# A change to a kernel

A Trainium2 kernel in raw Bass. Each change is traced through the code before it is run; then its result is given, and at the end why.

## The inputs

From the reference program:

~~~python
D_MODEL = 1024
BATCH = 1
SEQ = 2048
DEPTH = 1
DEC_BATCH = 8
DEC_SEQ = 8
PAST_LEN = 4096
PAGE_SIZE = 128
HEAD_DIM = 64
ATTN_WIDTH = D_MODEL // 2
N_HEADS = ATTN_WIDTH // HEAD_DIM
N_KV_HEADS = 2
Q_PER_KV = N_HEADS // N_KV_HEADS
KV_WIDTH = N_KV_HEADS * HEAD_DIM
N_IDX_HEADS = 4
IDX_DIM = 64
TOPK_MAX = 256
Q_BLOCK = 128
ROPE_THETA = 10000.0
SSM_WIDTH = D_MODEL - ATTN_WIDTH
SSM_GROUP = 16
N_SSM_GROUPS = SSM_WIDTH // SSM_GROUP
SSM_STATE = 64
DT_MIN = 1e-3
DT_MAX = 1e-1
D_FF = 4 * D_MODEL
RMS_EPS = 1e-6
NEG = -1e30
OFF_Q = 0
OFF_K = OFF_Q + ATTN_WIDTH
OFF_V = OFF_K + KV_WIDTH
OFF_QI = OFF_V + KV_WIDTH
OFF_KI = OFF_QI + N_IDX_HEADS * IDX_DIM
OFF_WI = OFF_KI + IDX_DIM
OFF_U = OFF_WI + N_IDX_HEADS
IN_WIDTH = OFF_U + SSM_WIDTH
kernel_name = 'hymba_dsa_s5_decoder_step'
~~~

The reference program's inputs, by name, type and shape:

~~~text
x_prompt: float32 [1, 2048, 1024]
x_sample: float32 [8, 8, 1024]
cache_k: float32 [1, 320, 128, 2, 64]
cache_v: float32 [1, 320, 128, 2, 64]
cache_kidx: float32 [1, 320, 128, 64]
state_ssm_re: float32 [1, 8, 32, 64]
state_ssm_im: float32 [1, 8, 32, 64]
page_table: int32 [8, 32]
norm_mix_pre: float32 [1, 1024]
w_in: float32 [1, 1024, 1604]
lambda_re: float32 [1, 32, 64]
lambda_im: float32 [1, 32, 64]
log_dt: float32 [1, 32]
b_re: float32 [1, 32, 64, 16]
b_im: float32 [1, 32, 64, 16]
c_re: float32 [1, 32, 16, 64]
c_im: float32 [1, 32, 16, 64]
d_skip: float32 [1, 512]
w_glu: float32 [1, 512, 512]
b_glu: float32 [1, 512]
w_out: float32 [1, 1024, 1024]
norm_mix_post: float32 [1, 1024]
norm_ffn_pre: float32 [1, 1024]
w_up: float32 [1, 1024, 4096]
w_down: float32 [1, 4096, 1024]
norm_ffn_post: float32 [1, 1024]
~~~

## The kernel

This version passes the check below. Parts that the changes do not touch are left out, as marked.

~~~python
from contextlib import ExitStack
import numpy as np
import concourse.bass as bass
from concourse import mybir
from concourse.alu_op_type import AluOpType as ALU
ACT = mybir.ActivationFunctionType
AX = mybir.AxisListType
F32 = mybir.dt.float32
F32R = mybir.dt.float32r
I32 = mybir.dt.int32
BF16 = mybir.dt.bfloat16
I8 = mybir.dt.int8
P = 128
D = 1024
KD = D // P
SEQ = 2048
NPT = SEQ // P
NT = NPT + 1
NTOK = NT * P
DECB, DECT = 8, 8
NS = DECB * DECT
# ... lines 22 to 24 left out
HD = 64
# ... lines 26 to 37 left out
EPS = 1e-6
NEG = -1e30
def inverse_root(dve, y, mean, root, tmp, step, done):
    dve.reciprocal(y, root).then_inc(step, 1)
    dve.wait_ge(step, done + 1)
    dve.tensor_tensor(tmp, y, y, ALU.mult).then_inc(step, 1)
    dve.wait_ge(step, done + 2)
    dve.tensor_tensor(tmp, tmp, mean, ALU.mult).then_inc(step, 1)
    dve.wait_ge(step, done + 3)
    dve.tensor_scalar(tmp, tmp, -0.5, 1.5, ALU.mult, ALU.add).then_inc(step, 1)
    dve.wait_ge(step, done + 4)
    return dve.tensor_tensor(y, y, tmp, ALU.mult)
def project_inputs(nc, A, ident, out_ok, stored):
    with ExitStack() as ctx:
        sb = lambda n, s, d=F32: ctx.enter_context(nc.sbuf_tensor(n + "_sb1", s, d))
        sem = lambda n: ctx.enter_context(nc.semaphore(n))
        R = {n: sb(n, s) for n, s in (("kiT", [P, NTOK]), ("V", [P, NT, P]), ("wi", [P, NT, NIH]))}
# ... lines 55 to 64 left out
        ssum = sb("ssum", [P, NT])
# ... lines 66 to 69 left out
        newton = newton_s[:]
# ... lines 71 to 87 left out
        sum_ok, rs_mid, rs_ok = sem("sum_ok"), sem("rs_mid"), sem("rs_ok")
        mean_ok, root_ok = sem("mean_ok"), sem("root_ok")
# ... lines 90 to 96 left out
        with nc.Block() as block:
# ... lines 98 to 125 left out
            def _(sp):
# ... lines 127 to 155 left out
            def _(act):
# ... lines 157 to 166 left out
                def evacuate(t):
# ... lines 168 to 174 left out
                    for j, (a, b) in enumerate(BANKS):
                        act.wait_ge(proj_ok, 4 * t + j + 1)
                        act.activation(pr[:, t % 2, a:b], pp[j][:, 0:b - a], ACT.Copy,
                                       scale=rstd[:, t:t + 1]).then_inc(pr_ok, 1)
# ... lines 179 to 203 left out
            def _(dve):
                def low_part(t):
# ... lines 206 to 208 left out
                    mean, root, y = mean_sq[:, t:t + 1], rms[:, t:t + 1], rstd[:, t:t + 1]
# ... lines 210 to 256 left out
            def _(pool):
# ... lines 258 to 275 left out
            def _(pe):
# ... lines 277 to 319 left out
        with nc.Block() as block:
            @block.gpsimd
            def _(pool):
                pool.sem_clear(range(min(s.num for s in spent), max(s.num for s in spent) + 1))
class Count:
# ... lines 325 to 329 left out
    def wait(self):
        self.eng.wait_ge(self.sem, self.n)
# ... lines 332 to 344 left out
def state_space(nc, A, ident, fin_st, keys_pool):
# ... lines 346 to 353 left out
    U8, W, Y, GL = 16, 40, 72, 104
    with ExitStack() as ctx:
        sb = lambda n, s, d=F32: ctx.enter_context(nc.sbuf_tensor(n + "_sb2", s, d))
        sem = lambda n: ctx.enter_context(nc.semaphore(n))
# ... lines 358 to 392 left out
        tab_ok, ur_ok, h_ok, y_st, z_ld = sem("tab_ok"), sem("ur_ok"), sem("h_ok"), sem("y_st"), sem("z_ld")
# ... lines 394 to 402 left out
        with nc.Block() as block:
# ... lines 404 to 411 left out
            def _(sp):
# ... lines 413 to 457 left out
            def _(pool):
# ... lines 459 to 462 left out
            def _(act):
# ... lines 464 to 499 left out
            def _(dve):
# ... lines 501 to 646 left out
            def _(pe):
# ... lines 648 to 676 left out
                pe.wait_ge(bank_free, W)
# ... lines 678 to 702 left out
        with nc.Block() as block:
            @block.gpsimd
            def _(pool):
                pool.sem_clear(range(min(s.num for s in spent), max(s.num for s in spent) + 1))
def blend(nc, A, ident):
    NG, NU, KQ = 4, DFF // P, 2
    ND = NU // KQ
    RING = 3
    nt = lambda g: 4 + (g == NG - 1)
# ... lines 712 to 739 left out
    PPC, NC, NK, NPAIR = KC // PAGE, PAST // KC, PAST + DECT, DECB // 2
# ... lines 741 to 744 left out
        for r in range(NPAIR):
            out += [(("SS", r, c), 1.5) for c in range(NC + 2)] + [(("SE", r), 3.0)]
            out += [(("SV", r, c), 1.5) for c in range(NC + 3)] + [(("SO", r, k), 1.0) for k in range(3)]
        return out
# ... lines 749 to 771 stand in the diff
        for u, c in main:
            out.append(u)
            a += c
            while i < len(side) and b + side[i][1] / 2 <= share * a / whole:
# ... lines 776 to 778 left out
        return out + [u for u, _ in side[i:]]
    samples = sample_units()
    cut = next(n for n, (u, _) in enumerate(samples) if u[0] == "SS")
    first = select_units(0)
    plan = [u for u, _ in first[:2]] + [("SQ",)] + [u for u, _ in first[2:12]]
    plan += merge(samples[1:cut], first[12:])
    plan += merge(samples[cut:], attend_units(0) + select_units(1)) + [("B",)]
    for g in range(NG - 1):
        units = feed_units(g)
        cut = next(n for n, (u, _) in enumerate(units) if u[0] == "U")
        end = next(n for n, (u, _) in enumerate(units) if u == ("D", g, ND - 2, 0))
        plan += merge(units[:cut], attend_units(g + 1))
        plan += merge(units[cut:end], select_units(g + 2) if g + 2 < NG else []) + [u for u, _ in units[end:]]
    plan += [u for u, _ in feed_units(NG - 1)] + [("Z",)]
    place = {u: n for n, u in enumerate(plan)}
# ... lines 794 to 800 stand in the diff
    feats_at = {u: [] for u in feed}
    for g in range(NG):
        if g == 0:
            splits_at["B",] += [("wo", 0, 0, k) for k in range(8)]
            feats_at["B",] += [(0, 0), (0, 1)]
        else:
            at = [("D", g - 1, ND - 2, 2), ("D", g - 1, ND - 2, 3), ("D", g - 1, ND - 1, 0), ("D", g - 1, ND - 1, 1)]
            for k in range(8):
                splits_at[at[k // 2]].append(("wo", g, 0, k))
            feats_at["D", g - 1, ND - 1, 2].append((g, 0))
            feats_at["D", g - 1, ND - 1, 3].append((g, 1))
        for i in range(2, nt(g)):
            feats_at["W", g, 0, i - 2].append((g, i))
        splits_at["W", g, 1, 0] += [("wo", g, 1, k) for k in range(8)]
        splits_at["W", g, 1, 1].append(("u", g, 0))
        splits_at["W", g, 1, 2].append(("u", g, 1))
        splits_at["U", g, 1].append(("u", g, 2))
        splits_at["U", g, 2].append(("u", g, 3))
        for m in range(ND - 2):
# ... lines 820 to 824 left out
        splits_at["D", g, ND - 2, 0].append(("d", g, NU - 2))
        splits_at["D", g, ND - 2, 1].append(("d", g, NU - 1))
    splits = [x for u in feed for x in splits_at[u]]
    split_no = {x: n + 1 for n, x in enumerate(splits)}
    feats = [x for u in feed for x in feats_at[u]]
    feat_no = {x: 2 * n for n, x in enumerate(feats)}
    def stream(g):
        out = [("u", g, j) for j in range(4)]
        for m in range(ND - 2):
            out += [("d", g, 2 * m), ("d", g, 2 * m + 1), ("u", g, 2 * m + 4), ("u", g, 2 * m + 5)]
        return out + [("d", g, c) for c in range(NU - 4, NU)]
    slot_of, turn_of, behind_of, loads_at = {}, {}, {}, {u: [] for u in feed}
    at_split = {x: u for u in feed for x in splits_at[u]}
    holder = {}
    for g in range(NG):
        for x in [("wo", g, h, k) for h in range(2) for k in range(8)] + stream(g):
# ... lines 841 to 847 left out
            where = max((feed.index(at_split[o]) for o in old), default=0)
            if x == ("u", g, 3):
                where = feed.index(("N", g, nt(g) - 1))
            loads_at[feed[where]].append(x)
            for s in mine:
                holder[s] = x
    bank_no, freed_by, n_free = {}, [], {"act": 0, "dve": 0}
    def fill(key, engine):
        bank_no[key] = len(freed_by)
# ... lines 857 to 863 stand in the diff
    for u in feed:
        if u[0] == "W":
            fill(u, "act")
        elif u[0] == "N":
# ... lines 868 to 870 left out
            for b in range(1 + (u[1] == NG - 1)):
                fill((*u, b), "act")
                n_hid += 1
                hid_no[*u, b] = n_hid
# ... lines 875 to 881 stand in the diff
                add_no[key] = n_add
            adds_of[u[1]] = n_add
    full_at = lambda key: bank_no[key] + 1
    nb = lambda g: 1 + (g == NG - 1)
    all_up = lambda g, j: full_at(("U", g, j, nb(g) - 1))
    all_down = lambda g, m: full_at(("D", g, m, 1, nt(g) - 1))
# ... lines 888 to 900 stand in the diff
        for t in ts:
            for h, u in pieces(t):
                n += 1
                piece_no[t, h, u] = n
# ... lines 905 to 932 left out
    m_d = nc.dram_tensor("m_d", (NPT, P, SEQ), BF16).ap()
    with ExitStack() as ctx:
# ... lines 935 to 938 left out
        R = {n: ctx.enter_context(nc.sbuf_tensor(n + "_sb", s, F32)) for n, s in (
# ... lines 940 to 943 left out
        at = [base]
# ... lines 945 to 949 left out
        X = [place_at(f"x_{n}", [P, KD, 512], F32R) for n in ("hi", "lo")]
        H = place_at("h", [P, 8 * 512], F32R)
        DN = place_at("dn", [P, 8 * 512], F32R)
        UP = place_at("up", [P, 4 * D], F32R)
# ... lines 954 to 957 left out
        gbuf = place_at("gbuf", [P, D])
        xs = place_at("xs", [P, D])
        assert at[0] <= base + MAIN
        ssum, mean, root, rs = (place_at(n, [P, n_stat]) for n in ("ssum", "mean", "root", "rs"))
        newton = place_at("newton", [P, 8])
        side = at[0] + (-at[0] % 64)
        at[0] = side
# ... lines 965 to 972 left out
        at[0] = side
# ... lines 974 to 984 left out
        at[0] = side
        XS = [place_at(f"xs_{n}", [P, KD, NS], F32R) for n in ("hi", "lo")]
# ... lines 987 to 992 left out
        at[0] = base
# ... lines 994 to 996 left out
        at[0] = base
# ... lines 998 to 1015 left out
        acc = lambda i: acc4[:, i, :] if i < 4 else accs[:]
# ... lines 1017 to 1030 left out
        g_pre = raw[:, 3, :]
        x_in = lambda i: (xs[:] if i % 2 else part[:].rearrange("p a n -> p (a n)"))
        f_in = xs[:].rearrange("p (s k q) -> p s k q", s=2, q=P)
        junk = hr[:].rearrange("p a n -> p (a n)")
# ... lines 1035 to 1038 left out
        def split_after(x):
            kind, g = x[0], x[1]
# ... lines 1041 to 1049 left out
        sem = lambda n: ctx.enter_context(nc.semaphore(n + "_b"))
# ... lines 1051 to 1056 left out
        raw_ld, wo_ld = [sem(f"raw_ld{i}_") for i in range(4)], [sem(f"wo_ld{i}_") for i in range(8)]
        hi_ok, lo_ok, ring_full, free_act, free_dve = (sem(x) for x in ("hi_ok", "lo_ok", "ring_full", "free_act", "free_dve"))
# ... lines 1059 to 1061 left out
        ss_ok, mean_ok, root_ok, rs_ok, newt = (sem(x) for x in ("ss_ok", "mean_ok", "root_ok", "rs_ok", "newt"))
        mixn_ok, res_ok, xn_ok, x_hi_ok, yn_ok, y_ok = (sem(x) for x in ("mixn_ok", "res_ok", "xn_ok", "x_hi_ok", "yn_ok", "y_ok"))
        x_ld, gp_ld, gb_ld, x2_ld = [sem("x_ld0_"), sem("x_ld1_")], sem("gp_ld"), sem("gb_ld"), sem("x2_ld")
        x2_st, y_st = [sem(f"x2_st{i}_") for i in range(5)], [sem(f"y_st{i}_") for i in range(5)]
# ... lines 1066 to 1072 left out
        spt_ld, ss_ld, kic_ld, kv_ld = sem("spt_ld"), sem("ss_ld"), [sem(f"kic_ld{i}_") for i in range(3)], [[sem(f"kv_ld{i}_{b}_") for i in range(SLOTS)] for b in range(2)]
# ... lines 1074 to 1079 left out
        wait = lambda eng, s, v: eng.wait_ge(s, v) if v > 0 else None
        def summed(eng, key):
            if sum_by[key] == "dve":
                eng.wait_ge(free_dve, freed_by[bank_no[key]][1])
            elif key[2] == 0:
                eng.wait_ge(free_act, freed_by[bank_no[key]][1])
            else:
                eng.wait_ge(add_pool, add_no[key])
# ... lines 1088 to 1115 left out
        with nc.Block() as block:
            @block.sync
            def _(sp):
                def load(x):
                    wait(sp, lo_ok, behind_of[x])
                    kind, g = x[0], x[1]
                    if kind == "wo":
                        src = A["w_out"][x[3], :, 512 * x[2]:512 * x[2] + 512]
                        sp.dma_start(raw_of(x), src).then_inc(wo_ld[slot_of[x]], 16)
                    else:
                        if x[2] == 3 and kind == "u":
                            sp.wait_ge(xn_ok, last_tile(g))
                        sp.dma_start(raw_of(x), A["w_up" if kind == "u" else "w_down"][x[2]]).then_inc(raw_ld[slot_of[x]], 16)
                def load_features(g, i):
                    t = tile0(g) + i
                    sp.wait_ge(aT_st[t % 2], 16 * (t // 2 + 1)) if t < NPT else sp.wait_ge(aT_st[1], 16 * (NPT // 2))
                    if i == 0:
                        wait(sp, res_ok, tile0(g))
                    for k, name in enumerate(("a_d", "so_d")):
                        wait(sp, f_lo, feat_no[g, i] + k - 1)
                        sp.dma_start(f_in[:, k], A[name][t]).then_inc(f_ld[k], 16)
                def load_x(g, i):
                    t = tile0(g) + i
                    if i == 0:
                        wait(sp, add_pool, adds_of[g - 1] if g else 0)
                    elif i == 1:
                        sp.wait_ge(f_lo, 2 * last_tile(g))
                    else:
                        sp.wait_ge(res_ok, t - 1)
                    sp.dma_start(x_in(i), A["x_all"][t * P:(t + 1) * P, :]).then_inc(x_ld[i % 2], 16)
                def feed_part(u):
                    kind, g = u[0], u[1] if len(u) > 1 else 0
                    if kind == "B":
# ... lines 1149 to 1151 left out
                    if kind == "B":
                        load_features(0, 0)
                    for f, i in feats_at[u]:
                        if i + 1 < nt(f):
                            load_features(f, i + 1)
                    if kind == "D" and (u[2], u[3]) == (ND - 2, 0) and g + 1 < NG:
                        load_features(g + 1, 0)
                    if kind == "W" and u[2:] == (1, 0):
                        wait(sp, yn_ok, tile0(g))
                        sp.dma_start(gbuf[:], A["g_post"]).then_inc(gb_ld, 16)
                        load_x(g, 0)
# ... lines 1163 to 1189 stand in the diff
                        sp.wait_ge(s_full, n_index[t])
                    sp.dma_start(qi[:, n % 2], A["qi_d"][t]).then_inc(qi_ld[n % 2], 16)
                n_index, seen = {}, []
                for ts in SELECT:
                    for t in ts:
                        seen.append(t)
                        n_index[t] = index_bank[seen[-3], NIH - 1, banks(seen[-3]) - 1] + 1 if len(seen) > 2 else 0
                def load_query(t, kv):
                    if t:
                        sp.wait_ge(sc_full, score_no[t - 1, QPK * kv + QPK - 1, banks(t - 1) - 1] + 1)
                    rows = slice(HD * kv, HD * kv + HD)
# ... lines 1201 to 1257 left out
                sp.dma_start(R["V"][:], A["V_d"][:, 0:NPT]).then_inc(kv_res, 16)
# ... lines 1259 to 1265 left out
                for u in plan:
                    if u[0] in SAMPLE:
                        sample_loads(sp, 0, u)
                        if u == ("SO", NPAIR - 1, 2):
                            sp.wait_ge(aTs_ok, 4 * NPAIR)
                            sp.dma_start(A["a_d"][NPT], aTs[:]).then_inc(aTs_st, 16)
# ... lines 1272 to 1283 left out
                    elif u[0] == "Z":
                        for i in range(5):
                            sp.wait_ge(y_st[i], 16 * (NG if i < 4 else 1))
# ... lines 1287 to 1289 left out
            def _(pe):
# ... lines 1291 to 1327 left out
                def go_down(g, m, r):
# ... lines 1329 to 1332 left out
                    for h, i in down_banks(g)[2 * r:2 * r + 2]:
                        x = bank(("D", g, m, h, i))
                        tok, col = (slice(i * P, (i + 1) * P) if i < 4 else slice(0, P)), slice(512 * h, 512 * h + 512)
# ... lines 1336 to 1401 left out
                def sample_index(c):
                    rows = slice(HD * (c % 2), HD * (c % 2) + HD)
                    if c <= NC:
# ... lines 1405 to 1409 left out
                        for k in range(2):
                            for b in range(4 * k, 4 * k + 4):
                                src = kic[rows, (c // 2) % 3, b, :] if c < NC else R["kiT"][rows, SEQ + b * DECT:SEQ + (b + 1) * DECT]
# ... lines 1413 to 1415 left out
                    if c:
# ... lines 1417 to 1420 left out
                        wait(pe, wt_ok, w)
# ... lines 1422 to 1424 left out
                def sample_scores(r, c):
# ... lines 1426 to 1437 left out
                    wait(pe, ss_free, n - 1)
# ... lines 1439 to 1488 left out
                for u in plan:
# ... lines 1490 to 1497 left out
                    elif u[0] == "W":
                        project_out(*u[1:])
                    elif u[0] == "N":
# ... lines 1501 to 1506 left out
            def _(act):
                def split(x):
                    s = slot_of[x]
                    act.wait_ge((wo_ld if x[0] == "wo" else raw_ld)[s], 16 * turn_of[x])
                    wait(act, ring_full, split_after(x))
                    if x[0] == "u" and x[2] < 2 and x[1]:
                        act.wait_ge(y_ok, tile0(x[1]))
                    act.activation(split_of(x)[0], raw_of(x), ACT.Copy).then_inc(hi_ok, 1)
                def feature(g, i):
                    wait(act, ring_full, all_down(g - 1, ND - 2 if i < 2 else ND - 1) if g else 0)
                    n = feat_no[g, i]
# ... lines 1518 to 1530 stand in the diff
                    kind = u[0]
                    if kind == "W":
                        g, h, i = u[1:]
                        act.wait_ge(ring_full, full_at(u))
                        wait(act, y_st[i], 16 * g if i < 4 else 0)
                        act.activation(acc(i)[:, 512 * h:512 * h + 512], ring[bank_no[u] % RING][:], ACT.Copy).then_inc(free_act, 1)
                    elif kind == "N":
                        g, i = u[1:]
                        for b in range(2):
                            act.wait_ge(ring_full, full_at((*u, b)))
                            x = ring[bank_no[*u, b] % RING][:].rearrange("p (a q) -> p a q", a=4)
                            dst = X[0][:, 4 * b:4 * b + 4, i * P:(i + 1) * P] if i < 4 else XS[0][:, 4 * b:4 * b + 4, :]
                            act.activation(dst, x[:, :, 0:P if i < 4 else NS], ACT.Copy).then_inc(x_hi_ok, 1)
                    elif kind == "U":
                        g, j = u[1:]
                        for b in range(nb(g)):
                            act.wait_ge(ring_full, full_at((*u, b)))
                            wait(act, h_lo_ok, hid_done(g, j - 2) if j >= 2 else hid_done(g - 1, NU - 1) if g else 0)
                            s, w = (hr, 512) if b == 0 else (hrs, NS)
                            act.activation(s[:, j % 2, :], ring[bank_no[*u, b] % RING][:, 0:w], ACT.Relu).then_inc(free_act, 1)
                    elif kind == "D":
                        g, m, r = u[1:]
                        for h, i in down_banks(g)[2 * r:2 * r + 2]:
                            key = ("D", g, m, h, i)
                            if sum_by[key] != "act":
                                continue
                            act.wait_ge(ring_full, full_at(key))
                            if m == 0:
                                dst = acc(i)[:, 512 * h:512 * h + 512]
                            else:
                                dst = part[:, add_no[key] % 2, :]
                                wait(act, add_pool, add_no[key] - 2)
                            act.activation(dst, ring[bank_no[key] % RING][:], ACT.Copy).then_inc(free_act, 1)
                def behind_late(u):
# ... lines 1565 to 1567 left out
                    for b in range(nb(g)):
                        act.wait_ge(sq_ok, hid_no[*u, b])
                        m = j // 2
                        wait(act, ring_full, all_down(g, m - 2) if m >= 2 else full_at(("W", g, 1, nt(g) - 1)))
                        s, w = (hr, 512) if b == 0 else (hrs, NS)
                        act.activation(hid(j, b)[0][:, 0:w], s[:, j % 2, :], ACT.Copy).then_inc(h_hi_ok, 1)
                def feed_part(u):
                    kind, g = u[0], u[1] if len(u) > 1 else 0
                    behind(before[u])
                    for x in splits_at[u]:
                        split(x)
# ... lines 1579 to 1604 stand in the diff
                        act.wait_ge(causal_ok, n + 1)
                    act.wait_ge(trial_ok, UPPER * n + i + 1)
                    act.activation(junk_a[:, 0:width(t)], score[:, n % 3, 0:width(t)], ACT.Sign, bias=trial[:, 0:1].bitcast(F32),
                                   accum_out=count[:, 0:1]).then_inc(count_ok, 1)
                def select_part(s, p, k):
# ... lines 1610 to 1612 left out
                    if p < len(ts) and k % piece_step(p) == 0 and k // piece_step(p) < len(pieces(ts[p])):
# ... lines 1614 to 1616 left out
                        wait(act, comb_ok, r - 2)
# ... lines 1618 to 1622 left out
                def keep_output(t):
                    n = turn_no["o", t]
                    wait(act, aT_st[t % 2], 16 * (t // 2))
                    act.wait_ge(tr_full, n + 1)
                    act.activation(aT[:, t % 2], tr[n % 2][:].rearrange("p (f q) -> p f q", q=P), ACT.Copy).then_inc(tr_free, 1)
                def keep_prob(t, h, b):
                    i, j = turn_no["p", t, h, b], prob_no[t, h, b]
                    wait(act, pT_used, j - 2)
# ... lines 1631 to 1634 left out
                def raise_scores(t, h):
                    n = head_no[t, h]
                    act.wait_ge(nmx_ok, n + 1)
                    act.activation(prob[:, n % 2, 0:width(t)], prob[:, n % 2, 0:width(t)], ACT.Exp, bias=nmx[:, n % 2:n % 2 + 1],
                                   scale=HD ** -0.5, accum_out=rsum[:, t % 2, h:h + 1]).then_inc(prob_ok, 1)
# ... lines 1640 to 1646 left out
                def sample_part(u):
                    if u[0] == "SQ":
                        act.wait_ge(sc_ready, 1)
                        act.activation(qiS[:].rearrange("p b h t -> p h b t"),
                                       ring[2][:, 0:NIH * NS].rearrange("p (h b t) -> p h b t", h=NIH, t=DECT), ACT.Copy).then_inc(qiS_ok, 1)
                    elif u[0] == "SI" and u[1] <= NC:
# ... lines 1653 to 1655 left out
                        wait(act, wt_full, c - 1)
                        for k in range(2):
                            act.activation(rl[:, (2 * c + k) % 4, 0:m], ring[k][:, 0:m], ACT.Relu).then_inc(rl_ok, 1)
                    elif u[0] == "SF" and u[1] < BITS:
                        act.wait_ge(strial_ok, u[1] + 1)
                        act.activation(sjunk_a[:], smask[:, 0:CUT], ACT.Sign, bias=strial[:].bitcast(F32), scale=-1.0,
                                       accum_out=scount[:, 0:1]).then_inc(scount_ok, 1)
                    elif u[0] == "SE":
                        act.wait_ge(snmx_ok, u[1] + 1)
                        act.activation(sprob[:], sprob[:], ACT.Exp, bias=snmx[:], scale=HD ** -0.5, accum_out=srsum[:]).then_inc(sprob_ok, 1)
                    elif u[0] == "SV" and 0 <= u[2] - 1 <= NC:
# ... lines 1667 to 1669 left out
                        wait(act, sv_ok, n - 2)
# ... lines 1671 to 1674 left out
                    elif u[0] == "SO" and u[2] == 2:
                        r = u[1]
                        act.wait_ge(st_full, (NC + 2) * (r + 1))
                        for par in range(2):
                            for b in range(2):
                                rows, tok = slice(HD * par, HD * par + HD), (2 * r + b) * DECT
                                src = ring[0][rows, b * 64:b * 64 + 64].rearrange("p (f a t) -> p f a t", a=2, t=DECT)[:, :, par, :]
                                act.activation(aTs[rows, :, tok:tok + DECT], src, ACT.Copy).then_inc(aTs_ok, 1)
# ... lines 1683 to 1692 left out
            def _(pool):
                def square(u):
                    g, j = u[1:]
                    for b in range(nb(g)):
                        pool.wait_ge(free_act, freed_by[bank_no[*u, b]][1])
                        s = (hr if b == 0 else hrs)[:, j % 2, :]
                        pool.tensor_tensor(s, s, s, ALU.mult).then_inc(sq_ok, 1)
                def low(u):
                    g, j = u[1:]
                    for b in range(nb(g)):
                        pool.wait_ge(h_hi_ok, hid_no[*u, b])
                        s, w = (hr, 512) if b == 0 else (hrs, NS)
                        a, z = hid(j, b)
                        pool.tensor_tensor(z[:, 0:w], s[:, j % 2, :], a[:, 0:w].bitcast(F32), ALU.subtract).then_inc(h_lo_ok, 1)
                def add(u):
                    g, m, r = u[1:]
                    for h, i in down_banks(g)[2 * r:2 * r + 2]:
                        key = ("D", g, m, h, i)
                        if sum_by[key] != "act" or m == 0:
                            continue
                        pool.wait_ge(free_act, freed_by[bank_no[key]][1])
                        summed(pool, ("D", g, m - 1, h, i))
                        dst = acc(i)[:, 512 * h:512 * h + 512]
                        pool.tensor_tensor(dst, dst, part[:, add_no[key] % 2, :], ALU.add).then_inc(add_pool, 1)
                def feed_part(u):
                    kind, g = u[0], u[1] if len(u) > 1 else 0
                    old = before[u]
                    if old and old[0] == "U":
                        square(old)
# ... lines 1722 to 1728 stand in the diff
                        pool.wait_ge(x_ld[i % 2], 16 * (2 * g + i // 2 + 1))
                        pool.tensor_tensor(acc(i), acc(i), x_in(i), ALU.add).then_inc(res_ok, 1)
                    if kind == "U" and (g, u[2]) == (NG - 1, 0):
# ... lines 1732 to 1744 stand in the diff
                                       channel_multiplier=1).then_inc(ok, 1)
                def select_part(s, p, k):
                    ts = SELECT[s]
                    if p < len(ts) and k == (len(pieces(ts[p])) - 1) * piece_step(p) + 1:
                        t = ts[p]
                        pool.wait_ge(comb_ok, piece_no[t, NIH - 1, halves(t) - 1])
                        causal(score[:, turn_s[t] % 3, :], t, causal_ok)
                def sample_part(u):
                    sample_loads(pool, 1, u)
                    if u == ("SI", NC):
# ... lines 1755 to 1759 left out
                        for n in range(NKV):
                            rows = slice(HD * n, HD * n + HD)
                            pool.tensor_copy(qz[rows, :, n], q16[rows, :, 0:NS].rearrange("p a (b t) -> p b a t", t=DECT)).then_inc(sprep, 1)
# ... lines 1763 to 1777 left out
            def _(dve):
# ... lines 1779 to 1790 left out
                def behind(u):
                    if u is None:
                        return
                    if u[0] == "N":
                        g, i = u[1:]
                        for b in range(2):
                            dve.wait_ge(x_hi_ok, 2 * (tile0(g) + i) + b + 1)
                            x = ring[bank_no[*u, b] % RING][:].rearrange("p (a q) -> p a q", a=4)
                            at_, w = (slice(i * P, (i + 1) * P), P) if i < 4 else (slice(0, NS), NS)
# ... lines 1800 to 1802 left out
                    elif u[0] == "D":
                        g, m, r = u[1:]
                        for h, i in down_banks(g)[2 * r:2 * r + 2]:
                            key = ("D", g, m, h, i)
                            if sum_by[key] != "dve":
                                continue
                            dve.wait_ge(ring_full, full_at(key))
                            dst, x = acc(i)[:, 512 * h:512 * h + 512], ring[bank_no[key] % RING]
                            if m == 0:
                                dve.tensor_copy(dst, x[:]).then_inc(free_dve, 1)
# ... lines 1813 to 1826 stand in the diff
                    for x in splits_at[u]:
# ... lines 1828 to 1853 stand in the diff
                    s = score[:, turn_s[t] % 3, w0:w0 + w]
                    dve.wait_ge(s_free, index_bank[t, h, min(2 * u + 2, banks(t)) - 1] + 1)
                    x, wi = relu[:, r % 2, 0:w], R["wi"][:, t, h:h + 1]
                    if h == 0:
# ... lines 1858 to 1861 left out
                lower_trial = lambda t: slice(1 + turn_s[t] % 2, 2 + turn_s[t] % 2)
                def settle(k, t, b):
# ... lines 1864 to 1866 left out
                    now = slice(0, 1) if k == 0 else lower_trial(t)
# ... lines 1868 to 1880 left out
                def choose(t, part):
# ... lines 1882 to 1886 left out
                    if part == 0:
                        wait(dve, mask_st[(n + 1) % 2], 16 * ((n + 1) // 2))
# ... lines 1889 to 1892 left out
                    elif part == 1:
                        c.up(dve.tensor_scalar(z(2), z(2), float(TOPK), None, ALU.is_ge))
                        c.up(dve.tensor_tensor(z(1), z(1), z(0), ALU.subtract))
                        c.wait()
# ... lines 1897 to 1899 left out
                    elif part == 2:
# ... lines 1901 to 1903 left out
                        c.wait()
# ... lines 1905 to 1937 left out
                def mask_scores(t, h, b):
# ... lines 1939 to 1949 left out
                    dve.tensor_tensor_reduce(out=prob[:, n % 2, 512 * b:512 * b + w], in0=sc[i % 2][:, 0:w],
                                             in1=mk[:, t % 2, 512 * b:512 * b + w], scale=1.0,
                                             scalar=mx[:, n % 2, b - 1:b] if b else -3e38,
                                             op0=ALU.add, op1=ALU.max, accum_out=mx[:, n % 2, b:b + 1]).then_inc(sc_free, 1)
# ... lines 1954 to 1961 left out
                def sample_search(n):
# ... lines 1963 to 1979 left out
                    c.step(dve.tensor_scalar(sjunk[:, CUT:NK], smask[:, CUT:NK], strial[:].bitcast(F32), 0.0, ALU.is_ge, ALU.add,
                                             accum_out=scount[:, 1:2]))
# ... lines 1982 to 2008 left out
                def sample_part(u):
# ... lines 2010 to 2026 left out
                    elif u[0] == "SS" and 0 <= u[2] - 1 <= NC:
# ... lines 2028 to 2032 left out
                        dve.tensor_scalar(sprob[:, k * KC:k * KC + m], ring[n % 2][:, 0:m], 1.0, -3e38, ALU.mult, ALU.max,
                                          accum_out=smx[:, k:k + 1]).then_inc(ss_free, 1)
# ... lines 2035 to 2057 left out
def hybrid_layer(nc, A):
    A = dict(A)
    A["u_d"] = nc.dram_tensor("u_d", (NTOK, G * GC), F32).ap()
    for n in ("qh_d", "ql_d"):
        A[n] = nc.dram_tensor(n, (NT, P, 4, P), F32).ap()
    for n in ("kh_d", "kl_d"):
        A[n] = nc.dram_tensor(n, (P, NTOK), F32).ap()
# ... lines 2065 to 2075 left out
    with ExitStack() as ctx:
        ident = ctx.enter_context(nc.sbuf_tensor("ident_sb", [P, P], F32))
        ident_ld, stored, fin_st, keys_pool, *out_ok = (ctx.enter_context(nc.semaphore(n)) for n in ("ident_ld", "stored", "fin_st", "keys_pool", "out_ok0", "out_ok1"))
        with nc.Block() as block:
            @block.sync
            def _(sp):
# ... lines 2082 to 2147 left out
~~~

## The check

Each version is built for the chip and then run in the instruction-level simulator with its race detector on. The run must end, and the outputs must be finite and agree with the reference within bounds. A version can fail by a data race, a semaphore race, a deadlock, NaN or inf, wrong values, a read of memory that it has not written, or a refusal by the build. The simulator fills memory that was never written with NaN and refuses most reads of bytes that still belong to an earlier tile.

## Change 1, to the kernel above

~~~diff
--- before.py
+++ after.py
@@ -749,23 +749,17 @@
     SAMPLE = ("SQ", "SI", "SF", "SC", "SS", "SE", "SV", "SO")
     def feed_units(g):
         T = nt(g)
-        out = [(("W", g, 0, i), 5.4) for i in range(T)] + [(("W", g, 1, 0), 5.4), (("W", g, 1, 1), 5.4)]
-        for i in range(T):
-            out += [(("M1", g, i), 4.0)]
-            if i + 2 < T and i < 2:
-                out += [(("W", g, 1, i + 2), 5.4)]
-            if i == 1 and T == 5:
-                out += [(("W", g, 1, 4), 5.4)]
-            if i:
-                out += [(("N", g, i - 1), 2.0)]
-            out += [(("M2", g, i), 4.0)]
-        out += [(("N", g, T - 1), 2.0)]
+        out = [(("W", g, 0, i), 5.4) for i in range(T)]
+        at = [(2 * i, ("W", g, 1, i), 5.4) for i in range(T)] + [(2 * i + 12, ("N", g, i), 2.0) for i in range(T)]
+        at += [(2 * i + 3 + k, ("M", g, i, k), 0.8) for i in range(T) for k in range(9)]
+        out += [(u, c) for _, u, c in sorted(at, key=lambda x: (x[0], x[1][0] != "W", x[1][2]))]
         for j in range(NU):
             out += [(("U", g, j), 5.4)]
             if j % 2 and j >= 3:
                 out += [(("D", g, j // 2 - 1, q), 2.7) for q in range(T)]
-        out += [(("D", g, ND - 1, q), 2.7) for q in range(T)]
-        return out + [(("E", g), 4.0)]
+        at = [(2 * q, ("D", g, ND - 1, q), 2.7) for q in range(T)]
+        at += [(min(2 * i + 3, 2 * T - 1) + k if k < 4 else max(2 * i + 7, 2 * T + i), ("E", g, i, k), 0.8) for i in range(T) for k in range(5)]
+        return out + [(u, c) for _, u, c in sorted(at, key=lambda x: (x[0], x[1][0] != "D", x[1][2]))]
     def merge(main, side):
         whole, share = sum(c for _, c in main), sum(c for _, c in side) * 1.04
         out, a, b, i = [], 0.0, 0.0, 0
@@ -794,7 +788,8 @@
     for g in range(1, NG):
         assert place["A", g, n_bank(g) + 5] < place["D", g - 1, ND - 2, 0]
     feed = [u for u in plan if u[0] not in ("S", "A", "AB", *SAMPLE)]
-    queued = [u for u in feed if u[0] not in ("M1", "M2")]
+    is_last = lambda u: u[2] == nt(u[1]) - 1 and u[3] == 0
+    queued = [u for u in feed if u[0] not in "ME" or is_last(u)]
     before = {u: None for u in feed}
     before.update(zip(queued[1:], queued))
     splits_at = {u: [] for u in feed}
@@ -857,7 +852,7 @@
         n_free[engine] += 1
         freed_by.append((engine, n_free[engine]))
     tiles_of = lambda g: range(nt(g))
-    down_banks = lambda g: [(h, i) for h in range(2) for i in tiles_of(g)]
+    down_banks = lambda g: [(h, i) for i in tiles_of(g) for h in range(2)]
     beside_search = lambda u: any(v[0] == "S" for v in plan[max(place[u] - 4, 0):place[u] + 5])
     sum_by, add_no, n_add, adds_of = {}, {}, 0, {}
     hid_no, n_hid = {}, 0
@@ -875,7 +870,7 @@
         elif u[0] == "D":
             for h, i in down_banks(u[1])[2 * u[3]:2 * u[3] + 2]:
                 key = ("D", u[1], u[2], h, i)
-                sum_by[key] = "act" if i % 2 or beside_search(u) else "dve"
+                sum_by[key] = "act" if h or beside_search(u) else "dve"
                 fill(key, sum_by[key])
                 if u[2] and sum_by[key] == "act":
                     n_add += 1
@@ -888,13 +883,16 @@
     hid_done = lambda g, j: hid_no["U", g, j, nb(g) - 1]
     tile0 = lambda g: 4 * g
     last_tile = lambda g: tile0(g) + nt(g)
-    stat_no, chain_no, n = {}, {}, 0
+    sq_no, mean_no, root_no, rs_no, col_of = {}, {}, {}, {}, {}
+    steps = {"M": {0: sq_no, 5: sq_no, 1: mean_no, 6: mean_no, 2: root_no, 7: root_no, 3: rs_no, 8: rs_no},
+             "E": {0: sq_no, 1: mean_no, 2: root_no, 3: rs_no}}
+    norm_of = lambda u: (*u[:3], u[3] // 5)
     for u in feed:
-        if u[0] in ("M1", "M2", "E"):
-            chain_no[u] = len(chain_no)
-            stat_no[u] = n
-            n += nt(u[1]) if u[0] == "E" else 1
-    n_stat = n
+        if u[0] in steps and u[3] in steps[u[0]]:
+            no = steps[u[0]][u[3]]
+            no[norm_of(u)] = len(no) + 1
+            col_of.setdefault(norm_of(u), len(col_of))
+    n_stat = len(col_of)
     turn_s = {t: n for n, t in enumerate(t for ts in SELECT for t in ts)}
     piece_no, index_bank, n, m = {}, {}, 0, 0
     for ts in SELECT:
@@ -1163,27 +1161,28 @@
                         load_x(g, 1)
                         sp.wait_ge(lo_ok, split_no["wo", g, 1, 7])
                         sp.dma_start(g_pre, A["g_ffn_pre"]).then_inc(gp_ld, 16)
-                    if kind == "M1":
+                    if kind == "M" and u[3] == 5:
                         t = tile0(g) + u[2]
                         sp.wait_ge(res_ok, t + 1)
                         sp.dma_start(x2_d[t], acc(u[2])).then_inc(x2_st[u[2]], 16)
-                    if kind == "M2" and u[2] + 2 < nt(g):
-                        load_x(g, u[2] + 2)
+                        if u[2] + 2 < nt(g):
+                            load_x(g, u[2] + 2)
                     if kind == "U" and u[2] == 0:
                         sp.wait_ge(mixn_ok, last_tile(g))
                         sp.dma_start(gbuf[:], A["g_ffn"]).then_inc(gb_ld, 16)
-                    if kind == "E":
+                    if kind == "E" and is_last(u):
                         sp.wait_ge(ring_full, all_down(g, ND - 1))
                         for i in tiles_of(g):
                             dst = UP[:, i * D:(i + 1) * D].bitcast(F32) if i < 4 else xs[:]
                             if i == 4:
                                 sp.wait_ge(res_ok, last_tile(g))
                             sp.dma_start(dst, x2_d[tile0(g) + i]).then_inc(x2_ld, 16)
-                        for i in tiles_of(g):
-                            t = tile0(g) + i
-                            sp.wait_ge(y_ok, t + 1)
-                            dst, src = (A["y_p"][t * P:(t + 1) * P, :], acc(i)) if t < NPT else (A["y_s"], acc(i)[0:NS, :])
-                            sp.dma_start(dst, src).then_inc(y_st[i], 16)
+                    if kind == "E" and u[3] == 4:
+                        i = u[2]
+                        t = tile0(g) + i
+                        sp.wait_ge(y_ok, t + 1)
+                        dst, src = (A["y_p"][t * P:(t + 1) * P, :], acc(i)) if t < NPT else (A["y_s"], acc(i)[0:NS, :])
+                        sp.dma_start(dst, src).then_inc(y_st[i], 16)
                 def load_index(t):
                     n = turn_s[t]
                     if n >= 2:
@@ -1518,13 +1517,15 @@
                     for k in range(2):
                         act.wait_ge(f_ld[k], 16 * (n // 2 + 1))
                         act.activation(feat(i)[0][:, 4 * k:4 * k + 4], f_in[:, k], ACT.Copy).then_inc(f_hi, 1)
-                def square_sum(u, i):
-                    col = stat_no[u] + (i if u[0] == "E" else 0)
-                    act.activation(junk, acc(i), ACT.Square, accum_out=ssum[:, col:col + 1]).then_inc(ss_ok, 1)
-                def square_root(u, m):
-                    n = stat_no[u]
-                    act.wait_ge(mean_ok, chain_no[u] + 1)
-                    act.activation(root[:, n:n + m], mean[:, n:n + m], ACT.Sqrt).then_inc(root_ok, 1)
+                def square_sum(u):
+                    x = norm_of(u)
+                    wait(act, ss_ok, sq_no[x] - 1)
+                    act.activation(junk, acc(u[2]), ACT.Square, accum_out=ssum[:, col_of[x]:col_of[x] + 1]).then_inc(ss_ok, 1)
+                def square_root(u):
+                    x = norm_of(u)
+                    z = slice(col_of[x], col_of[x] + 1)
+                    act.wait_ge(mean_ok, mean_no[x])
+                    act.activation(root[:, z], mean[:, z], ACT.Sqrt).then_inc(root_ok, 1)
                 def behind(u):
                     if u is None:
                         return
@@ -1579,26 +1580,21 @@
                     behind_late(before[u])
                     for f in feats_at[u]:
                         feature(*f)
-                    if kind == "M1":
-                        i = u[2]
-                        act.wait_ge(free_act, freed_by[bank_no["W", g, 1, i]][1])
+                    if kind == "M" and u[3] == 0:
+                        act.wait_ge(free_act, freed_by[bank_no["W", g, 1, u[2]]][1])
                         wait(act, h_lo_ok, hid_done(g - 1, NU - 1) if g else 0)
-                        wait(act, ss_ok, stat_no[u])
-                        square_sum(u, i)
-                        square_root(u, 1)
-                    elif kind == "M2":
+                        square_sum(u)
+                    elif kind == "M" and u[3] == 5:
                         act.wait_ge(res_ok, tile0(g) + u[2] + 1)
-                        square_sum(u, u[2])
-                        square_root(u, 1)
-                    elif kind == "E":
+                        square_sum(u)
+                    elif kind == "E" and u[3] == 0:
                         act.wait_ge(h_lo_ok, hid_done(g, NU - 1))
-                        for i in tiles_of(g):
-                            for h in range(2):
-                                key = ("D", g, ND - 1, h, i)
-                                summed(act, key)
-                            act.wait_ge(ss_ok, stat_no[u] + i)
-                            square_sum(u, i)
-                        square_root(u, nt(g))
+                        for h in range(2):
+                            key = ("D", g, ND - 1, h, u[2])
+                            summed(act, key)
+                        square_sum(u)
+                    elif kind in "ME" and u[3] in (2, 7):
+                        square_root(u)
                 def count_upper(t, i):
                     n = turn_s[t]
                     if i == 0:
@@ -1722,7 +1718,7 @@
                         low(old)
                     elif old and old[0] == "D":
                         add(old)
-                    if kind == "M1":
+                    if kind == "M" and u[3] == 4:
                         i = u[2]
                         t = tile0(g) + i
                         pool.wait_ge(mixn_ok, t + 1)
@@ -1732,13 +1728,13 @@
                         pool.wait_ge(xn_ok, last_tile(g))
                         pool.memset(HS[:].bitcast(F32), 0.0).then_inc(pad_ok, 1)
                         pool.wait_ge(pad_ok, 1)
-                    if kind == "E":
-                        for i in tiles_of(g):
-                            t = tile0(g) + i
-                            pool.wait_ge(x2_ld, 16 * last_tile(g))
-                            pool.wait_ge(yn_ok, t + 1)
-                            z = UP[:, i * D:(i + 1) * D].bitcast(F32) if i < 4 else xs[:]
-                            pool.tensor_tensor(acc(i), acc(i), z, ALU.add).then_inc(y_ok, 1)
+                    if kind == "E" and u[3] == 4:
+                        i = u[2]
+                        t = tile0(g) + i
+                        pool.wait_ge(x2_ld, 16 * last_tile(g))
+                        pool.wait_ge(yn_ok, t + 1)
+                        z = UP[:, i * D:(i + 1) * D].bitcast(F32) if i < 4 else xs[:]
+                        pool.tensor_tensor(acc(i), acc(i), z, ALU.add).then_inc(y_ok, 1)
                 def causal(z, t, ok):
                     d = z[:, t * P:(t + 1) * P]
                     pool.affine_select(out=d, in_=d, compare_op=ALU.is_ge, fill=NEG, base=0, pattern=[[-1, P]],
@@ -1813,14 +1809,18 @@
                             else:
                                 summed(dve, ("D", g, m - 1, h, i))
                                 dve.tensor_tensor(dst, x[:], dst, ALU.add).then_inc(free_dve, 1)
-                def inverse(u, m):
-                    n = stat_no[u]
-                    s = slice(n, n + m)
-                    dve.wait_ge(ss_ok, n + m)
-                    dve.tensor_scalar(mean[:, s], ssum[:, s], 1.0 / D, EPS, ALU.mult, ALU.add).then_inc(mean_ok, 1)
-                    dve.wait_ge(root_ok, chain_no[u] + 1)
-                    inverse_root(dve, rs[:, s], mean[:, s], root[:, s], newton[:, 0:m], newt, 4 * chain_no[u]).then_inc(rs_ok, 1)
-                    dve.wait_ge(rs_ok, chain_no[u] + 1)
+                def mean_square(u):
+                    x = norm_of(u)
+                    z = slice(col_of[x], col_of[x] + 1)
+                    dve.wait_ge(ss_ok, sq_no[x])
+                    dve.tensor_scalar(mean[:, z], ssum[:, z], 1.0 / D, EPS, ALU.mult, ALU.add).then_inc(mean_ok, 1)
+                def scale(u, weight, done):
+                    x, i = norm_of(u), u[2]
+                    z = slice(col_of[x], col_of[x] + 1)
+                    dve.wait_ge(root_ok, root_no[x])
+                    inverse_root(dve, rs[:, z], mean[:, z], root[:, z], newton[:, 0:1], newt, 4 * (rs_no[x] - 1)).then_inc(rs_ok, 1)
+                    dve.wait_ge(rs_ok, rs_no[x])
+                    dve.scalar_tensor_tensor(out=acc(i), in0=acc(i), scalar=rs[:, z], in1=weight, op0=ALU.mult, op1=ALU.mult).then_inc(done, 1)
                 def feed_part(u):
                     kind, g = u[0], u[1] if len(u) > 1 else 0
                     behind(before[u])
@@ -1828,26 +1828,18 @@
                         split(x)
                     for f in feats_at[u]:
                         feature(*f)
-                    n = stat_no.get(u, 0)
-                    if kind == "M1":
-                        inverse(u, 1)
+                    if kind in "ME" and u[3] in (1, 6):
+                        mean_square(u)
+                    elif kind == "M" and u[3] == 3:
                         dve.wait_ge(gb_ld, 16 * (2 * g + 1))
-                        i = u[2]
-                        dve.scalar_tensor_tensor(out=acc(i), in0=acc(i), scalar=rs[:, n:n + 1], in1=gbuf[:],
-                                                 op0=ALU.mult, op1=ALU.mult).then_inc(mixn_ok, 1)
-                    elif kind == "M2":
-                        inverse(u, 1)
-                        i = u[2]
+                        scale(u, gbuf[:], mixn_ok)
+                    elif kind == "M" and u[3] == 8:
                         dve.wait_ge(gp_ld, 16 * (g + 1))
-                        dve.wait_ge(x2_st[i], 16 * (g + 1) if i < 4 else 16)
-                        dve.scalar_tensor_tensor(out=acc(i), in0=acc(i), scalar=rs[:, n:n + 1], in1=g_pre,
-                                                 op0=ALU.mult, op1=ALU.mult).then_inc(xn_ok, 1)
-                    elif kind == "E":
-                        inverse(u, nt(g))
+                        dve.wait_ge(x2_st[u[2]], 16 * (g + 1) if u[2] < 4 else 16)
+                        scale(u, g_pre, xn_ok)
+                    elif kind == "E" and u[3] == 3:
                         dve.wait_ge(gb_ld, 16 * (2 * g + 2))
-                        for i in tiles_of(g):
-                            dve.scalar_tensor_tensor(out=acc(i), in0=acc(i), scalar=rs[:, n + i:n + i + 1], in1=gbuf[:],
-                                                     op0=ALU.mult, op1=ALU.mult).then_inc(yn_ok, 1)
+                        scale(u, gbuf[:], yn_ok)
                 def combine(t, h, u):
                     r = piece_no[t, h, u]
                     w0, w = 1024 * u, part_w(width(t), 1024, u)
~~~

### Trace

1. The hunks, in order.
 - `feed_units`: M1/M2/E become `("M",g,i,k)` with k 0..8 and `("E",g,i,k)` with k 0..4, ordered by sort keys.
 - `queued`: drops M and E units except those passing `is_last`.
 - `down_banks`: order becomes tile-major.
 - `sum_by`: parity test on i becomes a test on h.
 - Numbering: `sq_no`, `mean_no`, `root_no`, `rs_no`, `col_of`, `n_stat`.
 - SP: x2 store and `load_x` at M k=5, x2 reload at the last E k=0, y store at E k=4.
 - ACT: `square_sum`, `square_root`, and their dispatch. Pool: residual add at M k=4, final add at E k=4. DVE: `mean_square`, `scale`, and their dispatch.

2. Sort order, T=4. W(1,i) has key 2i, giving 0,2,4,6. M(i,k) has key 2i+3+k. N(i) has key 2i+12. The tie-break is W first, then tile index. M(0,8) has key 11 and N(0) key 12. M(1,8) has key 13 and N(1) key 14. M(3,8) has key 17 and N(3) key 18. So each N follows its own xn scale. Sorting ends at `x[1][2]`: for W that is h=1, for M and N it is i. Ties on all three keep insertion order, since the key function never compares further, and two M of one tile never share a key. M(0,k) and N(0) at key 12: M(0) ends at 11, so no clash.

3. E order, T=4. D(q) has key 2q: 0,2,4,6. E(i,k<4) has key min(2i+3,7)+k; i=0: 3..6, i=1: 5..8, i=2: 7..10, i=3: 7..10. E(i,4) has key max(2i+7, 8+i): 8,9,11,13. k=3 of tile 0 is at 6, of 1 at 8, of 2 and 3 at 10; every k=4 follows its k=3. T=5: min(2i+3,9): 3,5,7,9,9; k=4 at max(2i+7,10+i): 10,11,12,13,15. Tile 3 k=3 is at 12, tile 4 at 12. Order holds.

4. `is_last` is u[2]==T-1 and u[3]==0. `queued` tests `u[0] not in "ME" or is_last(u)`; kinds such as "B", "Z", "W" have no membership in "ME", so `is_last` is evaluated only on M and E. What does `before` give? For T=4, the last M k=0 has key 9, after W(1,3) at 6; between them nothing is queued, so `before[M(3,0)]=W(1,3)`, and N(0) gets `before=M(3,0)`. ACT evacuates W(1,3) behind M(3,0), before its k=0 square waits `free_act`. W(1,i) is evacuated behind W(1,i+1) at key 2i+2, while M(i,0) is at 2i+3. Good.

5. E: last E k=0 for T=4 is at key 7, together with E(2,0). D(3) is at 6. `before[E(3,0)]=D(3)`, so evacuation of D(3) comes at E(3,0). E(2,0) at key 7 needs D(2), evacuated behind D(3) at 6: fine. E(0,0) at 3 needs D(0), processed behind D(1) at 2: fine. T=5: last E at 9 shares the key with E(3,0), D(4) at 8; D(3) is processed at 8. Good. Each D(q) now holds both halves of tile q, `down_banks[2r:2r+2]=[(0,r),(1,r)]`, matching the E schedule.

6. `all_down(g,m)=full_at(("D",g,m,1,nt-1))`: the last key in the new tile-major order is still (h=1,i=T-1). `all_up` is unchanged. PE in `go_down` uses the same `down_banks`. With `sum_by` = act when h=1, each tile's h=0 goes to DVE unless beside the search.

7. Does `part` indexed by `add_no[key] % 2` survive? ACT waits `add_pool >= add_no-2`, and Pool adds in unit order. `summed(pool, m-1)` handles either engine; `key[2]==0` on ACT gives the `free_act` wait. `add_no` is assigned in fill order, hence plan order, matching Pool's `add(before)` order. DVE's D branch at m>0 also calls `summed` for the previous m.

8. Counters. `mean_no` order follows feed order, and DVE runs feed units in order, so incs match. `rs_no` equally. newt base 4*(rs_no-1): `inverse_root` raises step three times plus a `step` by... the printed helper increments by reciprocal, mult, mult, tensor_scalar: four. Match. `sq_no` in ACT order: `wait(act, ss_ok, sq_no-1)` serialises `junk`. `root_no` covers k=2,7 of M and k=2 of E; ACT issues those in order.

9. `norm_of`: `(*u[:3], u[3]//5)`. M k=0..4 gives 0, k=5..8 gives 1. E k=0..4 gives 0. `col_of` unique per kind, group, tile, norm. `n_stat` total: 2*17+17=51, as before. Filter `kind in "ME" and u[3] in (2,7)`: kind "M" or "E" only; other letters "W", "N", "U", "D", "B", "Z" are not substrings. `u[3]` exists for both.

10. Cross-engine order. DVE at k=1 waits `ss_ok`, from ACT k=0; ACT k=2 waits `mean_ok`; DVE k=3 waits `root_ok`; Pool k=4 waits `mixn_ok>=t+1`. `mixn_ok` is raised in tile order, since keys at k=3 are 2i+6. ACT k=5 waits `res_ok`; SP k=5 stores x2 and DVE k=8 waits `x2_st`. All waits point to earlier plan units, so no cycle arises among these.

11. Does `load_x` still guard its buffers? M(i,5) calls `load_x(i+2)` with wait `res_ok>=t-1` where t=tile0+i+2, meaning tile i added. `x_in(i)` alternates xs and `part`. Pool's add waits `x_ld[i%2] >= 16*(2g+i//2+1)`. For g=3, i=4 uses x_ld[0] at 16*9: groups give two each, 6+3=9. Good. `load_x(0)` writes `part` after `adds_of[g-1]`; `load_x(1)` writes xs after `f_lo`.

12. `junk` aliases `hr`. M k=0 waits `h_lo_ok` of the previous group, and M(0,0) precedes the others on ACT. For E, k=0 waits `hid_done(g,NU-1)`. DVE's in-place scale on `acc(i)` at E k=3 follows root, which follows the square. The h=0 and h=1 sums are covered by `summed`.

13. Can SP's last E k=0 stall an earlier need? It waits `all_down(g,ND-1)`, at key 7, after D(3) was issued by PE. PE needs a RING of 3 banks freed by ACT/DVE: D(3)'s banks reuse those of D(2) and D(1), freed behind D(3) and at the last E. In between on DVE, E(0,3) at 6 waits `root_ok`, ACT E(0,2) at 5, all on D(0). No blockage. T=4 E(1,0) at key 5 needs D(1), evacuated behind D(2) at 4.

14. x2 reload writes UP, the `u` weight splits. UP's readers include the U matmuls, and `all_down` waits on the later PE work; next-group `u` splits on ACT wait `y_ok, tile0`. That wait covers j<2 only on ACT; later ones follow in queue. The split's DVE low part follows `hi_ok` in lines left out. xs for i=4 waits `res_ok` of the last tile.

15. xs with features: `load_features(g+1,0)` writes `f_in` (= xs) at D(ND-2,0) after `res_ok>=tile0(g+1)`, while x2 goes to xs only for g=3. `feats_at` for D(ND-1,2),(ND-1,3) still exist with T≥4.

16. Does the next group's W evacuation overwrite `acc(i)` early? It waits `y_st[i] >= 16*g`, and `y_st[i]` is raised by the SP at E k=4 after `y_ok>=t+1`. `y_ok` is raised in tile order 8,9,11,13. SP k=4 precedes the next W in its own order. gbuf: `load g_post` for the next group waits `yn_ok >= tile0(g)`; `g_ffn` at U0 waits `mixn_ok`. Counts hold.

17. Is each raise of `xn_ok` and each N consistent on PE? N on PE waits presumably `xn_ok` in lines left out; tile order is 2i+11, ascending. `g_pre` sits in raw[:,3]; the `u` 3 load waits `xn_ok` of the last tile and lands at N(last), after M(last,8). The SP's issue there has M(last,5) before it.

18. `splits_at["W",g,1,1]`, `["W",g,1,2]` exist; W(1,2) now comes at key 4, after M(0,0) at 3 and M(0,1) at 4. ACT's split of ("u",g,1) waits `y_ok>=tile0(g)`, raised by Pool in the previous group's E. Pool reaches that without new ACT work of group g. The `behind` of W on DVE does nothing relevant.

19. The riskiest access is the tile-wise E scale of `acc(i)` while other tiles are still summed; `summed(act, key)` for both halves of that tile closes it through ss_ok, mean_ok and root_ok. The traced counts agree, and the forecast is a pass, with residual doubt over lines left out.

Verdict before the run: it passes the check (chance of passing: 77 in 100).

### Result

The version passed the check. It also gave the right result on a Trainium2 chip.

## Why change 1 passed

A near version deadlocked:

~~~text
DeadlockException: Deadlock detected!
simulate(): machine quiescent with 8 timeline(s) still parked — deadlock:
  Core 0: ACT waits for an instruction of its own.
  Core 0: ACT is stuck at I-27971 (Activation, kernel.py:1523): free_act_b (Sem172) is 4 and must be >= 5. ACT I-27978 (Activation, kernel.py:1537) would add 1, but comes 4 instructions after this wait, on the same engine; 575 more instructions would add to it.
  Core 0: DVE is stuck at I-38809 (TensorTensor, kernel.py:1779): hi_ok_b (Sem169) is 16 and must be >= 17. ACT I-27980 (Activation, kernel.py:1513) would add 1, but comes 5 instructions after I-27971, where ACT is stuck; 303 more instructions would add to it.
[cut]
~~~

From that version to this one:

~~~diff
--- before.py
+++ after.py
@@ -751,6 +751,6 @@
         T = nt(g)
         out = [(("W", g, 0, i), 5.4) for i in range(T)]
-        at = [(2 * i, ("W", g, 1, i), 5.4) for i in range(T)] + [(2 * i + 10, ("N", g, i), 2.0) for i in range(T)]
-        at += [(2 * i + 1 + k, ("M", g, i, k), 0.8) for i in range(T) for k in range(9)]
+        at = [(2 * i, ("W", g, 1, i), 5.4) for i in range(T)] + [(2 * i + 12, ("N", g, i), 2.0) for i in range(T)]
+        at += [(2 * i + 3 + k, ("M", g, i, k), 0.8) for i in range(T) for k in range(9)]
         out += [(u, c) for _, u, c in sorted(at, key=lambda x: (x[0], x[1][0] != "W", x[1][2]))]
         for j in range(NU):
~~~

The fragile place is ACT's first square of a tile. At `("M", g, i, 0)` it runs `act.wait_ge(free_act, freed_by[bank_no["W", g, 1, u[2]]][1])`, with i = `u[2]`. ACT itself evacuates bank W(g,1,i), and only at the next unit in `queued`, through `behind(before[u])`. So that unit must come no later than M(i,0) on ACT's own queue.

With `(2 * i + 3 + k, ("M", g, i, k), 0.8)`, M(i,0) has key 2i+3 and W(g,1,i+1) key 2i+2, so the evacuation is issued first. For the last tile, `is_last` keeps M(T-1,0) in `queued`, and `feed_part` calls `behind` before the wait.

The near version gave M(i,0) key 2i+1. M(0,0) at 1 then stood before W(0,1,1) at 2. Group 0 has four W(0,0,i) frees, and the fifth is W(0,1,0): exactly "free_act_b (Sem172) is 4 and must be >= 5", with I-27978 later on the same engine. DVE waits for split 17, by the order of `splits_at` `("u", 0, 0)` at W(0,1,1), behind the stuck ACT.

N moved by the same 2, so N(i) at 2i+12 still follows M(i,8) at 2i+11. The deciding rule comes from the code and the message: an engine must not wait on an increment that its own later instruction makes.

The trace in hindsight. Step 4 decided it: W(1,i) evacuated at key 2i+2, M(i,0) at 2i+3, the last tile by its own `behind`. Step 18 is false: "W(1,2) now comes at key 4, after M(0,0) at 3 and M(0,1) at 4"; at key 4 the sort puts W first, so it precedes M(0,1). Step 13 is false: banks of D(2) and D(1) "freed behind D(3) and at the last E"; D(1) is freed behind D(2), D(2) behind D(3), and only D(3) at the last E. Steps 14 and 17 ("presumably") rested partly on left-out lines; the pass settles those doubts for this run. Step 19 named a different riskiest access, the scale at E, than the one the near version broke.

To carry over. When a schedule is cut into smaller units and an engine frees a bank only at its next queued unit, check that the free is issued before the first wait for it on the same engine, for the first tile and for the last.
